# A change to a kernel

A Trainium2 kernel in raw Bass. Each change is traced through the code before it is run; then its result is given, and at the end why.

## The inputs

From the reference program:

~~~python
D_MODEL = 1024
BATCH = 1
SEQ = 512
DEPTH = 1
CHUNK = 64
Q_BLOCK = 128
EPS = 1e-6
NEG_INF = -1e30
N_ATTN_HEADS = 8
HEAD_DIM = D_MODEL // (2 * N_ATTN_HEADS)
V_HEAD_DIM = 2 * HEAD_DIM
QK_WIDTH = N_ATTN_HEADS * 2 * HEAD_DIM
ATTN_WIDTH = N_ATTN_HEADS * V_HEAD_DIM
D_RNN = (5 * D_MODEL) // 4
RNN_BLOCK = 64
N_RNN_BLOCKS = D_RNN // RNN_BLOCK
CONV_WIDTH = 4
RG_C = 8.0
N_BRANCH = 2
IN_SPLITS = (QK_WIDTH, 2 * QK_WIDTH, 2 * QK_WIDTH + ATTN_WIDTH,
             2 * QK_WIDTH + ATTN_WIDTH + D_RNN, 2 * QK_WIDTH + ATTN_WIDTH + 2 * D_RNN)
IN_COLS = 2 * QK_WIDTH + ATTN_WIDTH + 2 * D_RNN + N_BRANCH * D_MODEL
PEER_HEADS = 8
PEER_N_KEYS = 128
PEER_N_EXPERTS = PEER_N_KEYS ** 2
PEER_QDIM = 256
PEER_HALF = PEER_QDIM // 2
PEER_TOPK = 16
PEER_BLOCK = 128
MEM_LEN = 256
HEAD_DIM_2 = 64
ATTN_WIDTH_2 = D_MODEL // 2
N_Q_HEADS = ATTN_WIDTH_2 // HEAD_DIM_2
N_KV_HEADS = N_Q_HEADS // 4
Q_PER_KV = N_Q_HEADS // N_KV_HEADS
WINDOW = 128
BLOCK = 128
def setup_inputs(seed=0):
    out = dict(first_inputs(seed))
    for name, value in second_inputs(seed + 1).items():
        if name != "x":
            out[name + "_2"] = value
    return out
def setup_inputs(seed=0):
    import zlib
    import numpy as np
    out = dict(_drawn_inputs(seed))
    spreads = {}
    factors = {'b_gate': 4.836,
     'q_norm_g': 3.118,
     'k_norm_g': 2.879,
     'lambda_k2': 5.692,
     'subln_g': 2.781,
     'b_rg_a': 8.0,
     'b_rg_x': 8.0,
     'g_ffn1_2': 2.948,
     'g_mix_2': 3.229,
     'g_q_2': 8.0,
     'g_k_2': 8.0,
     'sinks_2': 200.0,
     'b_dw_2': 17.972,
     'g_conv_ln_2': 17.658,
     'b_conv_ln_2': 44.163,
     'g_mem_2': 8.0,
     'g_mq_2': 8.0,
     'g_mk_2': 8.0,
     'g_ffn2_2': 3.291}
    for name, (base, spread) in spreads.items():
        noise = np.random.default_rng([zlib.crc32(name.encode()), seed]).standard_normal(out[name].shape)
        drawn = base * np.exp(spread * noise) if base else spread * noise
        out[name] = jnp.asarray(drawn.astype(out[name].dtype))
    for name, factor in factors.items():
        out[name] = (out[name] * factor).astype(out[name].dtype)
    return out
~~~

## The kernel

This version passes the check below. Parts that the changes do not touch are left out, as marked.

~~~python
from contextlib import ExitStack
import concourse.bass as bass
from concourse import mybir
F32 = mybir.dt.float32
F32R = mybir.dt.float32r
BF16 = mybir.dt.bfloat16
U32 = mybir.dt.uint32
I32 = mybir.dt.int32
ALU = mybir.AluOpType
ACT = mybir.ActivationFunctionType
# ... lines 11 to 16 stand in the diff
INV_FREQ = [1.0, 0.1939227432012558, 0.03760603070259094, 0.007292664609849453,
            0.0014142135623842478, 0.00027424818836152554, 5.3182957344688475e-05,
            1.0313385246263351e-05]
PCOLS = {}
def _cols():
    at = 0
# ... lines 23 to 55 left out
    for step in peer_order():
# ... lines 57 to 63 left out
        for half in range(2):
# ... lines 65 to 78 left out
class Signal:
    def __init__(self, sem, step=1):
        self.sem, self.step, self.n, self.at = sem, step, 0, {}
    def up(self, *names):
        self.n += self.step
        for name in names:
            self.at[name] = self.n
        return self.sem
class Blank:
    def then_inc(self, sem, n):
        return self
# ... lines 90 to 95 left out
class Waits:
    def __init__(self, eng, units):
        self.eng, self.seen, self.units, self.j = eng, {}, units, 0
    def wait_ge(self, signal, name):
        counting = not self.eng
        v = name if isinstance(name, int) else signal.at.get(name, 0) if counting else signal.at[name]
        if v > self.seen.get(id(signal), 0) and not counting:
            self.seen[id(signal)] = v
            self.eng.wait_ge(signal.sem, v)
# ... lines 105 to 109 left out
def f(ap):
    return ap.bitcast(F32)
# ... lines 112 to 149 left out
        for _ in range(n):
# ... lines 151 to 174 left out
    for _ in side:
# ... lines 176 to 180 left out
def peer_order():
    out, s = [], 0
    def u(n):
        nonlocal s
        for _ in range(min(n, 1024 - s)):
            out.append(("u", s))
            s += 1
# ... lines 188 to 191 left out
    for n, step in enumerate((("top", 0, 0), ("top", 0, 1), ("cand", 0), ("best", 0), ("pick", 0, 0), ("pick", 0, 1), ("share", 0))):
        out.append(step + ((0, 2),))
        u((4, 4, 8, 8, 4, 4, 8)[n])
    for h in range(8):
# ... lines 196 to 203 left out
        for c, step in enumerate(("cand", "best")):
# ... lines 205 to 207 left out
            u(8 if h else 8 * c)
        for c in range(2):
# ... lines 210 to 231 stand in the diff
def mixer_unit(step, late=False):
    what, at = step[0], 1 if late else 0
    if what in ("v2", "u0", "ug0"):
        return "w_in2", {"v2": 5, "u0": 6, "ug0": 8}[what], 1024
    if what == "proj" and step[2] == at:
        x = step[1]
        return "w_in2", {"u1": 7, "ug1": 9}[x] if x in ("u1", "ug1") else IN2[x[1]], 1024
    if what == "taps" and step[2] == at:
# ... lines 240 to 245 left out
    bank = {("q", 0): (1, None), ("qs", 0): (1, ("q", 0)), ("qt", 0): (1, ("qs", 0))}
    before = {0: "kt", 1: ("qt", 0), 4: "ug0"}
# ... lines 248 to 255 left out
        bank[x] = (b, before[b])
        before[b] = x
# ... lines 258 to 365 left out
        step = next(taps, None)
# ... lines 367 to 390 left out
        for row in late:
# ... lines 392 to 401 left out
    for step in taps:
        out.append(step)
    for row in late:
        out.append(("low", row))
    for g in (side, beside):
        for _ in g:
            pass
    return out, bank
def build(nc, a, out):
    with ExitStack() as ctx:
        signals = []
        def signal(name, step=1):
            signals.append(Signal(ctx.enter_context(nc.semaphore(name)), step))
            return signals[-1]
        base = 16512
        pos = [base]
        def at(name, cols, dt, offset=None, size=4):
            off = pos[0] if offset is None else offset
            t = nc.alloc_sbuf_tensor_at(name, [128, cols], dt, offset=off)
            if offset is None:
                pos[0] += (cols * size + 31) // 32 * 32
            return t, off
        NRAW, NW = 5, 5
        raw_t, _ = at("raw", NRAW * 1024, F32)
        whl_t, _ = at("whl", NW * 2048, F32R)
        X_t, _ = at("X", 4096, F32)
        H_t, h_off = at("H", 8192, F32R)
        GA_t, _ = at("GA", 8192, F32, offset=h_off)
        S_t, s_off = at("S", 16384, F32R)
        ST_t, _ = at("ST", 16384, F32, offset=s_off)
        scr_t, scr_off = at("scr", 10 * 512, F32)
# ... lines 433 to 439 stand in the diff
        idb_t, _ = at("idb", 128, BF16, size=2)
        m2b_t, _ = at("m2b", 256, BF16, size=2)
        m1b_t, _ = at("m1b", 64, BF16, size=2)
        sm_t, _ = at("sm", 256, F32)
        su_t, _ = at("su", 256, U32)
        assert pos[0] <= nc.sbuf_usable_end
        pb = ctx.enter_context(nc.psum_tensor("pb", [128, 4096], F32))
        bank = [pb[:, 512 * i:512 * i + 512] for i in range(8)]
        gd = nc.dram_tensor("gd", [128, 128, 512], F32).ap()
        ad = nc.dram_tensor("ad", [128, 128, 512], F32).ap()
# ... lines 450 to 454 left out
        ident, ones, blk, iota = cst(C_ID, 128), cst(C_ONE, 128), cst(C_BLK, 128), cst(C_IOTA, 128)
        perm, invf, eps, eps2, hpi = cst(C_PERM, 128), cst(C_INVF, 1), cst(C_EPS, 1), cst(C_EPS2, 1), cst(C_HPI, 1)
        def cut(ap, n, w=512):
# ... lines 458 to 463 stand in the diff
        units = unit_order()
        unit_at = {u[:2]: j for j, u in enumerate(units)}
# ... lines 466 to 475 left out
        prod, act, dve, pool = signal("pe_products"), signal("act_results"), signal("dve_results"), signal("pool_results")
        w_hi, w_lo = signal("weight_high_parts"), signal("weight_low_parts")
        w_in = [signal(f"weights_landed{i}", 16) for i in range(NRAW)]
        x_in = [signal(f"x_landed{i}", 16) for i in range(4)]
        cst_in, prm_in, lam_in = signal("constants_landed", 16), signal("parameters_landed", 16), signal("lambdas_landed", 16)
        pos_in, mem_in = signal("positions_landed", 16), [signal(f"memory_landed{i}", 16) for i in range(4)]
        gate_out = [signal(f"gate_stored{i}", 16) for i in range(3)]
        gate_in = [signal(f"gate_landed{i}", 16) for i in range(4)]
# ... lines 484 to 493 stand in the diff
        rhf, rlf = cut(ST_t, 10), cut(ST_t[:, 5120:10240], 10)
# ... lines 495 to 514 left out
        posu, pt = su_t[:, 128:192], su_t[:, 192:256]
        I1, I2, TS = scr[0], scr[1], scr[2]
# ... lines 517 to 532 stand in the diff
        g_clear = gd.rearrange("i p t -> (i p t)").rearrange("(z p f) -> z p f", z=32, p=128)
        def share_of(h):
            return ST_t[:, 3264 + 64 * (h % 2):3328 + 64 * (h % 2)]
        def ga(p):
            o = (ST_t[:, 8192:16384] if p < 4 else GA_t)[:, 2048 * (p % 4):2048 * (p % 4) + 2048]
            return o[:, 0:2 * TD], o[:, 1024:1024 + 2 * TD]
# ... lines 539 to 588 left out
        def tensor(eng, e):
# ... lines 590 to 594 left out
            def linear(j, o, hh, hl, ready, done, ks=range(8), kk=8, n=T, start=True, stop=True):
                q.wait_ge(w_lo, j + 1)
                for k in ks:
                    q.wait_ge(dve, ready[k])
                    c = slice(128 * k, 128 * k + 128)
                    last = triple(o[:, 0:n], whi(j)[:, c], wlo(j)[:, c], hh[k], hl[k],
                                  start and k == 0, stop and k == kk - 1)
                if k == kk - 1:
                    last.then_inc(prod.up(("w", j), done), 1)
# ... lines 604 to 808 left out
            def experts():
                q.wait_ge(act, ("o_sq", 7))
                h2 = [("h", "2", k) for k in range(8)]
                ju = None
                for step in choice:
                    what = step[0]
                    if what == "u":
                        i, k = step[1] // 8, step[1] % 8
                        if k == 0:
                            ju = q.unit("pu", i)
                            if i > 1:
# ... lines 820 to 826 stand in the diff
                        j = q.unit("w_pq", n)
                        if n == 0:
# ... lines 829 to 835 left out
                    elif what == "sk":
# ... lines 837 to 844 left out
                        for b in range(4):
                            t = slice(128 * b, 128 * b + 128)
                            last = triple(bank[sk_bank[c]][:, t], qh[c][:, t], ql[c][:, t], whi(j), wlo(j), True, True)
# ... lines 848 to 857 stand in the diff
                        if k % 4 == 0 and n > 3:
                            q.wait_ge(act, ("put", n - 4))
# ... lines 860 to 864 left out
                for g in range(16):
                    w = wac[g % 2]
                    for half in range(2):
                        for p in range(4):
# ... lines 869 to 871 left out
                            for i in range(2):
                                for d in range(4):
                                    m = 4 * half + d
                                    if p == 0 and i == 0:
                                        if g:
# ... lines 877 to 884 stand in the diff
                                    if (g, p, i) == (15, 3, 1):
                                        q.wait_ge(dve, ("tail", 63))
                                        last = e.matmul(bank[m][:, TD:T], tail_sum[:, 128 * m:128 * m + 128], sel, start=True,
# ... lines 888 to 927 left out
            def mixer():
# ... lines 929 to 946 left out
                for step in mixing:
# ... lines 948 to 1038 left out
                    elif what == "scores":
                        n = step[1]
                        i, qb = n // 4, n % 4
                        first, _, key = mix_from(n)
# ... lines 1043 to 1071 left out
                    elif what == "values":
                        n = step[1]
                        first, _, key = mix_from(n)
# ... lines 1075 to 1099 left out
        def scalar(eng, e):
# ... lines 1101 to 1108 left out
            def run(func, o, x, own=False, **kw):
                table(func, own)
                return e.activation(o, x, func, **kw)
            def copy(o, x):
                return e.activation(o, x, ACT.Copy)
# ... lines 1114 to 1228 left out
            def first_attention():
                for step in attention:
# ... lines 1231 to 1239 left out
                    elif what == "k1":
# ... lines 1241 to 1244 left out
                        run(ACT.Square, qkf[i][2], bank[1]).then_inc(act.up(("k_sq", h)), 1)
# ... lines 1246 to 1293 left out
                    elif what == "values" and step[1] % 4 == 3:
# ... lines 1295 to 1297 left out
                        run(ACT.Square, ohf[h], obank).then_inc(act.up(("o_sq", h)), 1)
# ... lines 1299 to 1303 left out
            def merge():
                for m in range(8):
                    s = scr[m % 4]
                    q.wait_ge(gate_in[m % 4], ("gate", 8 + m))
                    run(ACT.Sigmoid, s, s, bias=prm("b_gate", m)).then_inc(act.up(("agate", m)), 1)
# ... lines 1309 to 1317 left out
            def experts():
                norm("2", scr, scr[8], bank[7], Hh, lambda: split(unit_at["w_pq", 0] + NW - 1))
                for step in choice:
                    what = step[0]
                    if what == "u":
                        i, k = step[1] // 8, step[1] % 8
                        if k == 0:
                            weights("pu", i)
                        if k == 7:
# ... lines 1327 to 1333 stand in the diff
                        if n == 0:
                            weights("w_pq", 0)
# ... lines 1336 to 1344 left out
                        weights("w_pq", n)
                    elif what == "sk":
# ... lines 1347 to 1356 stand in the diff
                        q.wait_ge(dve, ("shifted", h, b0))
                        run(ACT.Exp, soft, soft).then_inc(act.up(("shares", h, b0)), 1)
                acts(0)
                for g in range(16):
# ... lines 1361 to 1366 stand in the diff
                                gained("3", p, ("pv", 15, p), "g_ffn1_2", Hh)
                for k in range(4, 8):
                    gained("3", k, ("pv", 15, k), "g_ffn1_2", Hh)
            def acts(g, ps=range(4)):
                for p in ps:
# ... lines 1372 to 1377 left out
                    copy(wac[g % 2][0][:, 1024 * p:1024 * p + 2 * TD], ga(n)[1]).then_inc(act.up(("wact_hi", n)), 1)
            def ffn(tag):
                f_ = "1" if tag == "3" else "2"
                beside = before_mixer() if tag == "3" else iter(())
                for gi in range(4):
                    for i in range(FG[gi][0], sum(FG[gi])) if gi < 3 else ():
# ... lines 1384 to 1389 left out
                        run(ACT.Silu, s, s).then_inc(act.up(("silu", tag, i)), 1)
# ... lines 1391 to 1401 left out
            def before_mixer():
                q.wait_ge(dve, "angle")
                cs, sn = cos_t[:, 0:512], cos_t[:, 512:1024]
                run(ACT.Sin, sn, scr[1]).then_inc(act.up("sin"), 1)
                q.wait_ge(dve, "abs_angle")
                run(ACT.Sin, cs, scr[3], scale=-1.0, bias=hpi).then_inc(act.up("cos"), 1)
# ... lines 1408 to 1411 left out
            def mixer():
# ... lines 1413 to 1417 left out
                for c in range(2):
                    q.wait_ge(prod, ("mem", c))
                    copy(mklf[c], bank[2 + c][:, 0:256])
                    run(ACT.Square, mkhf[c], bank[2 + c][:, 0:256]).then_inc(act.up(("mk_sq", c)), 1)
# ... lines 1422 to 1426 left out
                for step in mixing:
# ... lines 1428 to 1433 left out
                    if what == "kraw":
                        q.wait_ge(prod, "k2")
                        copy(klf, bank[0])
                        run(ACT.Square, khf, bank[0]).then_inc(act.up("k2_sq"), 1)
# ... lines 1438 to 1448 left out
                    elif what == "glu0":
                        q.wait_ge(prod, ("ug2", 0))
                        q.wait_ge(dve, "k2_scaled")
                        run(ACT.Sigmoid, scr[7], bank[4]).then_inc(act.up(("sig", 0)), 1)
# ... lines 1453 to 1461 left out
                    elif what == "qraw":
# ... lines 1463 to 1468 left out
                        run(ACT.Square, qdf[i % 2][0], b).then_inc(act.up(("mq_sq", i)), 1)
# ... lines 1470 to 1487 left out
                    elif what == "craw":
                        q.wait_ge(prod, ("taps", 3))
                        run(ACT.Identity, ylf[5], bank[5], bias=prm("b_dw_2", 1)).then_inc(act.up("c_raw"), 1)
                    elif what == "ccentre":
                        for c in range(2):
                            q.wait_ge(dve, ("c_centre", c))
                            run(ACT.Square, yhf[4 + c], ylf[4 + c]).then_inc(act.up(("c_sq", c)), 1)
                    elif what == "csum2":
                        root(("c_ln", "c_r"), bank[mixbank["cs2"][0]], scr[6], 256, "csum2")
                    elif what == "cscale":
                        for c in range(2):
                            q.wait_ge(dve, ("c_scaled", c))
                            run(ACT.Silu, ylf[4 + c], ylf[4 + c], bias=prm("b_conv_ln_2", c)).then_inc(act.up(("c_silu", c)), 1)
# ... lines 1501 to 1503 left out
                    elif what == "soft":
                        n = step[1]
                        first, end, _ = mix_from(n)
# ... lines 1507 to 1521 left out
                    elif what == "mixed":
                        n = step[1]
                        row, t, o = mix_row(n), slice(128 * (n % 4), 128 * (n % 4) + 128), 256 * (n % 2)
                        q.wait_ge(prod, ("mvalues", n))
                        copy(ylf[row][0:64, t], obank[0:64, o:o + 128])
                        copy(ylf[row][64:128, t], obank[64:128, o + 128:o + 256]).then_inc(act.up(("mixed", n)), 1)
                        if n % 4 == 3:
                            q.wait_ge(act, ("mixed", n))
                            copy(yh[row], ylf[row]).then_inc(act.up(("y_hi", row)), 1)
# ... lines 1531 to 1542 left out
        def vector(eng, e):
            q, lo_done = Waits(eng, units), [0]
            def then(inst, *names):
                inst.then_inc(dve.up(*names), 1)
                q.wait_ge(dve, dve.n)
            def tt(o, x, y, op):
                return e.tensor_tensor(o, x, y, op)
            def ts(o, x, s1, op0, s2=None, op1=None):
# ... lines 1551 to 1558 stand in the diff
                    q.wait_ge(w_hi, j + 1)
                    tt(wlo(j), raw(j), f(whi(j)), ALU.subtract).then_inc(w_lo.up(), 1)
# ... lines 1561 to 1563 left out
            def gained(tag, k, gain, hi, lo, done):
                q.wait_ge(act, ("ghi", tag, k))
                stt(lo[k], X[k], prm(gain, k), f(hi[k]), ALU.mult, ALU.subtract).then_inc(dve.up(done), 1)
            def norm(tag, xs, gains, sq, r, hi, lo, mid=lambda: None):
                mid()
                for k in range(9):
                    if k < 8:
                        q.wait_ge(act, ("rstd", tag))
                        stt(sq[k], xs[k], gains[k], r, ALU.mult, ALU.mult).then_inc(dve.up(("scaled", tag, k)), 1)
# ... lines 1573 to 1577 left out
            def scalars():
# ... lines 1579 to 1583 left out
                e.tensor_reduce(sm_t[:, 1:2], sm_t[:, 192:256], AX_X, ALU.add).then_inc(dve.up("lambda_sums"), 1)
# ... lines 1585 to 1602 left out
            def conv4(c, beside=()):
# ... lines 1604 to 1614 left out
                stt(cv, pad[i][:, 29:541], w[0], cv, ALU.mult, ALU.add).then_inc(dve.up(("conv", c)), 1)
# ... lines 1616 to 1618 left out
            def rnn_gates(pair):
# ... lines 1620 to 1625 left out
                for c in pair:
                    m = scr[3 * (c % 2) + 2]
                    q.wait_ge(act, ("decay2", c))
                    stt(m, rhf[c], 1.0, m, ALU.add, ALU.mult).then_inc(dve.up(("mult2", c)), 1)
# ... lines 1630 to 1776 left out
            def experts():
                norm("2", X, gains("norm2_g"), scr, scr[8], Hh, Hl)
                q.wait_ge(prod, ("out", 7))
                for step in choice:
# ... lines 1781 to 1822 left out
                    elif what == "best":
# ... lines 1824 to 1828 left out
                        tt(soft, top, top[:, :, 0:1].to_broadcast([128, b1 - b0, 16]), ALU.subtract).then_inc(
# ... lines 1830 to 1843 left out
                    elif what == "share":
                        h, (b0, b1) = step[1:]
                        top, soft = TSv[:, b0:b1, h, :], share_of(h).rearrange("p (b k) -> p b k", b=4)[:, b0:b1]
                        total, at_ = sm_t[:, b0:b1], ST[:, 3392:3456].rearrange("p (b k) -> p b k", b=4)[:, b0:b1]
                        then(stt(at_, I1v[:, b0:b1, h, :], 128.0, I2v[:, b0:b1, h, :], ALU.mult, ALU.add))
                        then(stt(at_, at_, 512.0, tok[:, b0:b1], ALU.mult, ALU.add))
                        then(e.tensor_copy(place[:, b0:b1, h, :], at_))
                        q.wait_ge(act, ("shares", h, b0))
                        then(e.tensor_reduce(total, soft, AX_X, ALU.add))
# ... lines 1853 to 1864 stand in the diff
                            q.wait_ge(tail_in, "lists")
                            ts(expert, picks, 9, ALU.logical_shift_right).then_inc(dve.up("experts"), 1)
# ... lines 1867 to 1869 left out
                        tt(o1.rearrange("p (u i) -> p u i", u=4), iota.unsqueeze(1).to_broadcast([128, 4, 128]),
                           I1t[:, 4 * n:4 * n + 4].unsqueeze(2).to_broadcast([128, 4, 128]), ALU.is_equal)
# ... lines 1872 to 1875 left out
                acts(0)
                for g in range(16):
                    for half in range(2):
                        for p in range(4):
                            weights("pv", (2 * g + half) * 4 + p)
                            if half == 0 and g < 15:
# ... lines 1882 to 1888 stand in the diff
                            tt(X[m][:, t], X[m][:, t], bank[m][:, t], ALU.add).then_inc(dve.up(("pv", g, m)), 1)
# ... lines 1890 to 1899 stand in the diff
                    q.wait_ge(row_in[j % 4], ("row", j))
                    if j == 0:
                        ts(tail_sum, tail_row[0], w, ALU.mult).then_inc(dve.up(("tail", 0)), 1)
                    else:
                        q.wait_ge(dve, ("tail", j - 1))
                        stt(tail_sum, tail_row[j % 4], w, tail_sum, ALU.mult, ALU.add).then_inc(dve.up(("tail", j)), 1)
            def acts(g, ps=range(4)):
                for p in ps:
                    n = 4 * g + p
                    x, y = ga(n)
                    if n < 4:
                        q.wait_ge(gd_in[n], ("gd", n))
# ... lines 1912 to 1916 left out
            def ffn(tag):
                f_ = "1" if tag == "3" else "2"
                beside = before_mixer() if tag == "3" else iter(())
                for gi in range(4):
# ... lines 1921 to 1934 left out
                    if gi:
                        for m in range(8):
                            weights("wd" + f_, (gi - 1) * 8 + m)
                            q.wait_ge(prod, ("down", tag, gi, m))
                            stt(X[m], bank[down_bank(gi, m)], 0.5, X[m], ALU.mult, ALU.add).then_inc(
# ... lines 1940 to 1944 left out
            def before_mixer():
# ... lines 1946 to 1957 left out
                stt(r, ang, -1.0, ang, ALU.mult, ALU.max).then_inc(dve.up("abs_angle"), 1)
# ... lines 1959 to 1961 left out
            def mixer():
# ... lines 1963 to 1965 left out
                def sink(i):
                    e.tensor_copy(both[:, :, 256:257], prm("sinks_2", 2 * i, 2).unsqueeze(2)).then_inc(dve.up(("sink", i)), 1)
# ... lines 1968 to 1971 left out
                for step in mixing:
# ... lines 1973 to 1978 left out
                    if what == "kscale":
                        q.wait_ge(act, "k2_r")
                        stt(klf, klf, prm("g_k_2"), scr[7], ALU.mult, ALU.mult).then_inc(dve.up("k2_scaled"), 1)
# ... lines 1982 to 2032 left out
                    elif what == "cj":
                        j = step[1]
                        q.wait_ge(dve, ("cv", j - 1) if j else "c0")
                        stt(ylf[4], pad[0][:, 2 + j:514 + j], wd2[0][j], ylf[4], ALU.mult, ALU.add).then_inc(
                            dve.up(("cv", j)), 1)
                    elif what == "ccentre":
                        q.wait_ge(prod, "csum1")
                        for c in range(2):
                            stt(ylf[4 + c], bank[mixbank["cs1"][0]], -1.0 / 256, ylf[4 + c], ALU.mult, ALU.add).then_inc(
                                dve.up(("c_centre", c)), 1)
                    elif what == "cscale":
                        q.wait_ge(act, "c_r")
                        for c in range(2):
                            stt(ylf[4 + c], ylf[4 + c], prm("g_conv_ln_2", c), scr[6], ALU.mult, ALU.mult).then_inc(
# ... lines 2047 to 2051 left out
                    elif what == "soft":
                        n = step[1]
                        first, end, _ = mix_from(n)
# ... lines 2055 to 2059 left out
                    elif what == "weigh":
# ... lines 2061 to 2069 left out
                        tt(wide(weighed[n % 2])[:, :, k:256], exps[n % 2][:, :, k:256],
                           rc.unsqueeze(2).to_broadcast([128, 2, 256 - k]), ALU.mult).then_inc(dve.up(("mweigh", n)), 1)
# ... lines 2072 to 2077 left out
                    elif what == "low":
                        row = step[1] if step[1] < 4 else step[1] + 2
                        q.wait_ge(act, ("y_hi", row))
                        tt(yl[row], ylf[row], f(yh[row]), ALU.subtract).then_inc(dve.up(("y", row)), 1)
                for m in range(8):
# ... lines 2083 to 2085 left out
                    tt(X[m], X[m], bank[out_bank[m][0]], ALU.add).then_inc(dve.up(("x", "4", m)), 1)
# ... lines 2087 to 2090 left out
            def by_position(x, s, b, turned, sin_done, done, before=None):
# ... lines 2092 to 2094 left out
                tt(s, b, cos_t[:, 512:1024], ALU.mult).then_inc(dve.up(sin_done), 1)
                tt(x, x, cos_t[:, 0:512], ALU.mult).then_inc(dve.up(), 1)
                q.wait_ge(dve, dve.n)
                tt(x, x, s, ALU.add).then_inc(dve.up(done), 1)
# ... lines 2099 to 2105 left out
        def gpsimd(eng, e):
            q = Waits(eng, units)
            def squares(tag, xs, ready):
                for k, x in enumerate(xs):
# ... lines 2110 to 2112 left out
                    if k:
                        q.wait_ge(pool, pool.n)
                        e.tensor_tensor(sum_sq, sum_sq, one_sq, ALU.add).then_inc(
                            pool.up(*([("sq", tag)] if k == len(xs) - 1 else [])), 1)
            q.wait_ge(cst_in, "cst")
# ... lines 2118 to 2153 stand in the diff
            squares("3", X, lambda k: (dve, ("pv", 15, k)))
            q.wait_ge(prod, ("sums", "3"))
# ... lines 2156 to 2159 left out
        def sync(eng, e):
# ... lines 2161 to 2239 left out
                for m in range(8):
                    weights("w_out", m)
# ... lines 2242 to 2251 stand in the diff
                for i in (2 * p, 2 * p + 1):
                    q.wait_ge(spilled[i % 3], ("act", i))
                for o, d in ((x, gd), (y, ad)) if p > 3 else ((y, ad),):
                    e.dma_start(o.rearrange("p (i t) -> p i t", i=2), dense(d, p)).then_inc(ga_in[p % 4].up(("ga", p)), 16)
            def experts():
                for step in choice:
                    what = step[0]
                    if what == "u":
                        i, k = step[1] // 8, step[1] % 8
                        if k == 0:
# ... lines 2262 to 2286 stand in the diff
                for p in range(4):
                    load_ga(4 + p)
                for g in range(16):
                    for half in range(2):
                        for p in range(4):
                            weights("pv", (2 * g + half) * 4 + p)
                            if half == 0 and g < 14:
                                load_ga(4 * (g + 2) + p)
            def ffn(tag):
                f_ = "1" if tag == "3" else "2"
                for gi in range(4):
# ... lines 2298 to 2300 left out
                    if gi:
                        for m in range(8):
                            weights("wd" + f_, (gi - 1) * 8 + m)
                            if tag == "3" and gi == 2 and m == 0:
                                q.wait_ge(dve, ("h", "3", 7))
                                e.dma_start(scr[0].bitcast(I32), a["pos"]).then_inc(pos_in.up("positions"), 16)
# ... lines 2307 to 2341 left out
        def _(eng):
            sync(eng, eng)
        @block.scalar
        def _(eng):
            scalar(eng, eng)
        @block.vector
        def _(eng):
            vector(eng, eng)
        @block.gpsimd
        def _(eng):
            gpsimd(eng, eng)
        @block.tensor
        def _(eng):
            tensor(eng, eng)
def _layout(inputs):
# ... lines 2357 to 2387 left out
    d["sk"] = np.ascontiguousarray(z["peer_sub_keys"][0].reshape(16, 128, 128).transpose(0, 2, 1))
    d["pu"] = np.ascontiguousarray(
# ... lines 2390 to 2396 stand in the diff
        wd = tiles(z[f"w_{nm}_down_2"][0])
        full = np.zeros((24, 128, 1024), f32)
# ... lines 2399 to 2459 left out
~~~

## The check

Each version is built for the chip and then run in the instruction-level simulator with its race detector on. The run must end, and the outputs must be finite and agree with the reference within bounds. A version can fail by a data race, a semaphore race, a deadlock, NaN or inf, wrong values, a read of memory that it has not written, or a refusal by the build. The simulator fills memory that was never written with NaN and refuses most reads of bytes that still belong to an earlier tile.

## Change 1, to the kernel above

~~~diff
--- before.py
+++ after.py
@@ -11,6 +11,7 @@
 AX_X = mybir.AxisListType.X
 T = 512
 TD = 448
+UROWS = 16
 D = 1024
 EPS = 1e-6
 LAM_INIT = 0.2
@@ -210,22 +211,28 @@
             out.append(("pick", h, c, bs))
             u(8 if h else 8 * c)
         out.append(("share", h, bs))
-        u(24 if h == 7 else 8 if h else 0)
+        u(24 if h == 7 else 16 if h else 0)
     out.append(("over",))
     u(8)
     for q in range(3):
         out.append(("rows", q))
-    for q in range(16):
-        if q + 3 < 16:
+    out.append(("turn_x",))
+    for q in range(32):
+        if q + 3 < 32:
             out.append(("rows", q + 3))
         for k in range(4 * q, 4 * q + 4):
             out.append(("g", k))
             if k % 4 == 3 and q:
                 out.append(("put", q - 1))
-            u(3)
-    out.append(("put", 15))
-    u(64)
+            u(2)
+        if q == 16:
+            u(24)
+    out.append(("put", 31))
+    u(32)
     out.append(("ga",))
+    for j in range(UROWS):
+        u(8 * (127 - UROWS + j) - s)
+        out.append(("dot", j))
     u(1024)
     return out
 IN2 = (0, 1, 2, 3, 10, 11)
@@ -433,7 +440,7 @@
         scr_r, _ = at("scr_r", 10 * 512, F32R, offset=scr_off)
         pad_t, pad_off = at("pad", 2 * 544, F32)
         pad_r, _ = at("pad_r", 2 * 544, F32R, offset=pad_off)
-        place_t, _ = at("place", 512, I32, offset=pad_off)
+        place_t, _ = at("place", 576, I32, offset=pad_off)
         cst_t, _ = at("cst", NC_, F32)
         prm_t, _ = at("prm", NP, F32)
         cos_t, _ = at("rope", 1024, F32)
@@ -458,6 +465,7 @@
             return [ap[:, w * k:w * k + w] for k in range(n)]
         X = cut(X_t, 8)
         Hh, Hl = cut(H_t, 8), cut(H_t[:, 4096:8192], 8)
+        Hdh, Hdl = [x[:, 0:TD] for x in Hh], [x[:, 0:TD] for x in Hl]
         scr = cut(scr_t, 10)
         pad = cut(pad_t, 2, 544)
         ST = ST_t[:, :]
@@ -484,10 +492,11 @@
         spilled = [signal(f"acts_stored{i}", 16) for i in range(3)]
         zeroed = signal("table_of_weights_cleared", 16)
         put_in = [signal(f"shares_added{i}", 16) for i in range(3)]
-        tail_in, picked = signal("last_tokens_lists_landed", 16), [signal(f"last_tokens_acts_landed{i}", 16) for i in range(2)]
+        tail_in, half_in = signal("last_tokens_lists_landed", 16), signal("half_block_lists_landed", 16)
+        urow_in = [signal(f"rows_of_first_table_landed{i}", 16) for i in range(4)]
         row_in = [signal(f"rows_of_second_table_landed{i}", 16) for i in range(4)]
         gd_in = [signal(f"first_weights_landed{i}", 16) for i in range(4)]
-        g_out = [signal(f"shares_stored{i}", 16) for i in range(2)]
+        g_out = signal("shares_stored", 16)
         ga_in = [signal(f"acts_and_weights_landed{i}", 16) for i in range(4)]
         x_out = signal("result_stored", 16)
         rh, rl = cut(S_t, 10), cut(S_t[:, 5120:10240], 10)
@@ -517,16 +526,20 @@
         I1v, I2v, TSv = (z.rearrange("p (b h k) -> p b h k", b=4, h=8) for z in (I1, I2, TS))
         pq_bank, sk_bank = (2, 6), (3, 7)
         tok = cst(C_TOK, 4).unsqueeze(2).to_broadcast([128, 4, 16])
-        place = place_t[:, :].rearrange("p (b h k) -> p b h k", b=4, h=8)
+        place = place_t[:, 0:512].rearrange("p (b h k) -> p b h k", b=4, h=8)
         over = ST[:, 3456:3840]
         I1t, I2t, TSt = cut(over, 3, 128)
         share_t, act_t, sel, tail_w = (sm_t[:, 64 * i:64 * i + 64] for i in range(4))
         picks, expert = su_t[:, 0:64], su_t[:, 64:128]
-        place_u = place_t[:, :].bitcast(U32).rearrange("p (b h k) -> p b h k", b=4, h=8)
+        place_u = place_t[:, 0:512].bitcast(U32).rearrange("p (b h k) -> p b h k", b=4, h=8)
         tail_sum = scr_t[:, 0:1024]
         tail_row = [scr_t[:, 1024 * i + 1024:1024 * i + 2048] for i in range(4)]
-        a_rows = ad.rearrange("i p t -> (i p t)").unsqueeze(1)
-        stage = [ST[:, 3840 + 4096 * i:7936 + 4096 * i].rearrange("p (i t) -> p i t", i=128) for i in range(2)]
+        half_place = place_t[:, 512:576].rearrange("p (h k) -> p h k", h=8)
+        half_share = pad_t[:, 576:640].rearrange("p (h k) -> p h k", h=8)
+        x_tail, x_rows = ST[:, 0:1024], cos_t[:, :]
+        urow = [ST[:, 1024 * i + 1024:1024 * i + 2048] for i in range(4)]
+        uspare = ST[:, 5120:6144]
+        stage = ST[:, 3840:12032].rearrange("p (i t) -> p i t", i=128)
         hot1, hot2 = scr[3:7], cut(ST[:, 12032:14080], 4)
         gbank = [4, 5, 2, 3]
         g_rows = gd.rearrange("i p t -> (i p t)").unsqueeze(1)
@@ -820,7 +833,7 @@
                                 q.wait_ge(act, ("acts", i - 2))
                             else:
                                 q.wait_ge(dve, ("x", "1", 6 + i))
-                        linear(ju, bank[i % 2], Hh, Hl, h2, ("u", i), (k,))
+                        linear(ju, bank[i % 2], Hdh, Hdl, h2, ("u", i), (k,), n=TD)
                     elif what == "pq":
                         h, c = step[1:]
                         n = 2 * h + c
@@ -848,10 +861,18 @@
                         last.then_inc(prod.up(("w", j), ("sk", n)), 1)
                     elif what == "over":
                         q.wait_ge(dve, ("shared", 7, 1))
-                        for z in range(3):
-                            c = slice(128 * z, 128 * z + 128)
-                            last = e.transpose(bank[6][:, c], (I1, I2, TS)[z][:, 384:512], ident)
+                        for b in (2, 3):
+                            for z in range(3):
+                                c = slice(128 * z, 128 * z + 128)
+                                last = e.transpose(bank[9 - b][:, c], (I1, I2, TS)[z][:, 128 * b:128 * b + 128], ident)
                         last.then_inc(prod.up("over"), 1)
+                    elif what == "turn_x":
+                        q.wait_ge(dve, "over")
+                        q.wait_ge(dve, "x_tail")
+                        for k in range(8):
+                            c = slice(128 * (k % 4), 128 * (k % 4) + 128)
+                            last = e.transpose(bank[6 + k // 4][:, c], x_tail[:, 128 * k:128 * k + 128], ident)
+                        last.then_inc(prod.up("turn_x"), 1)
                     elif what == "g":
                         k, n = step[1], step[1] // 4
                         c = slice(128 * (k % 4), 128 * (k % 4) + 128)
@@ -877,8 +898,8 @@
                                             q.wait_ge(dve, ("pv", g - 1, m))
                                         else:
                                             q.wait_ge(act, ("acts", 127))
-                                            q.wait_ge(act, ("put", 15))
-                                            q.wait_ge(dve, "over")
+                                            q.wait_ge(act, ("put", 31))
+                                            q.wait_ge(act, "x_rows")
                                     r = slice(1024 * p + TD * i, 1024 * p + TD * i + TD)
                                     last = triple(bank[m][:, 0:TD], whi(j, 512 * i + 128 * d, 128), wlo(j, 512 * i + 128 * d, 128),
                                                   w[0][:, r], w[1][:, r], p == 0 and i == 0, p == 3 and i == 1)
@@ -1327,7 +1348,7 @@
                             q.wait_ge(prod, ("u", i))
                             if i > 2:
                                 q.wait_ge(spilled[i % 3], ("act", i - 3))
-                            run(ACT.Gelu_apprx_tanh, scr[7 + i % 3], bank[i % 2]).then_inc(act.up(("acts", i)), 1)
+                            run(ACT.Gelu_apprx_tanh, scr[7 + i % 3][:, 0:TD], bank[i % 2][:, 0:TD]).then_inc(act.up(("acts", i)), 1)
                     elif what == "pq":
                         h, c = step[1:]
                         n = 2 * h + c
@@ -1347,10 +1368,15 @@
                         weights("sk", 2 * step[1] + step[2])
                     elif what == "put":
                         n = step[1]
-                        g = n % 8
+                        g = n % 16
                         q.wait_ge(prod, ("g", n))
-                        copy(stage[n // 8 % 2][:, :, 4 * g:4 * g + 4].rearrange("p i u -> p u i"),
+                        if n > 15:
+                            q.wait_ge(g_out, ("g", 0))
+                        copy(stage[:, :, 4 * g:4 * g + 4].rearrange("p i u -> p u i"),
                              bank[gbank[n % 4]].rearrange("p (u i) -> p u i", u=4)).then_inc(act.up(("put", n)), 1)
+                    elif what == "turn_x":
+                        q.wait_ge(prod, "turn_x")
+                        copy(x_rows, pb[:, 3072:4096]).then_inc(act.up("x_rows"), 1)
                     elif what == "best":
                         h, (b0, b1) = step[1:]
                         soft = share_of(h)[:, 16 * b0:16 * b1]
@@ -1361,6 +1387,9 @@
                     for half in range(2):
                         for p in range(4):
                             weights("pv", (2 * g + half) * 4 + p)
+                            if 8 * g + 4 * half + p == 52:
+                                q.wait_ge(dve, ("dot", 63))
+                                run(ACT.Gelu_apprx_tanh, act_t, act_t).then_inc(act.up("tail_acts"), 1)
                             if half == 0 and g < 15:
                                 acts(g + 1, (p,))
                             elif half and g == 15:
@@ -1551,8 +1580,8 @@
                 if op1 is None:
                     return e.tensor_scalar(o, x, s1, None, op0)
                 return e.tensor_scalar(o, x, s1, s2, op0, op1)
-            def stt(o, x, s, y, op0, op1):
-                return e.scalar_tensor_tensor(out=o, in0=x, scalar=s, in1=y, op0=op0, op1=op1)
+            def stt(o, x, s, y, op0, op1, **kw):
+                return e.scalar_tensor_tensor(out=o, in0=x, scalar=s, in1=y, op0=op0, op1=op1, **kw)
             def split(upto):
                 while lo_done[0] < min(upto, len(units)):
                     j = lo_done[0]
@@ -1853,12 +1882,27 @@
                         then(e.reciprocal(total, total))
                         then(tt(top, soft, total.unsqueeze(2).to_broadcast([128, b1 - b0, 16]), ALU.mult),
                              ("shared", h, 1), *([("shared", h, 0)] if b0 == 0 else []))
+                        if b1 == 4:
+                            e.tensor_copy(half_place[0:64, h, :], place[0:64, 2, h, 0:8])
+                            e.tensor_copy(half_share[0:64, h, :], TSv[0:64, 2, h, 0:8]).then_inc(dve.up(("half", h)), 1)
                     elif what == "over":
                         e.tensor_copy(picks[64:128, :].rearrange("p (h k) -> p h k", h=8), place_u[64:128, 3, :, 8:16])
                         e.tensor_copy(share_t[64:128, :].rearrange("p (h k) -> p h k", h=8), TSv[64:128, 3, :, 8:16])
                         tt(sel, ident[:, 0:64], ident[:, 64:128], ALU.add).then_inc(dve.up("tails"), 1)
                         q.wait_ge(prod, "over")
-                        then(e.tensor_copy(over, bank[6][:, 0:384]), "over")
+                        over3 = over.rearrange("p (z t) -> p z t", z=3)
+                        for b in (2, 3):
+                            s = 64 * (3 - b)
+                            e.tensor_copy(over3[:, :, 64 * (b - 2):64 * (b - 2) + 64],
+                                          bank[9 - b][:, 0:384].rearrange("p (z t) -> p z t", z=3)[:, :, s:s + 64]).then_inc(
+                                dve.up(*(["over"] if b == 3 else [])), 1)
+                        q.wait_ge(dve, "over")
+                        xt = x_tail.rearrange("p (k a t) -> p k a t", k=8, a=2)
+                        xh, xl = (GA_t[:, 4096 * i:4096 * i + 4096].rearrange("p (k t) -> p k t", k=8)[:, :, TD:T] for i in range(2))
+                        for i in range(2):
+                            tt(xt[:, :, i, :], xh, xl, ALU.add).then_inc(dve.up(*(["x_tail"] if i else [])), 1)
+                    elif what == "dot":
+                        dot(step[1], urow[step[1] % 4], uspare)
                     elif what == "rows":
                         n = step[1]
                         if n == 4:
@@ -1882,7 +1926,10 @@
                                 acts(g + 1, (p,))
                             elif half and g == 15:
                                 gained("3", p, "g_ffn1_2", Hh, Hl, ("h", "3", p))
-                            tail(8 * g + 4 * half + p - 40)
+                            slot = 8 * g + 4 * half + p
+                            if slot < 64 - UROWS:
+                                dot(slot + UROWS, tail_row[slot % 4], tail_sum)
+                            tail(slot - 54)
                         for d in range(4):
                             m, t = 4 * half + d, slice(0, TD if g < 15 else T)
                             q.wait_ge(prod, ("pv", g, m))
@@ -1890,10 +1937,15 @@
                             if g == 15 and m > 4:
                                 gained("3", m - 1, "g_ffn1_2", Hh, Hl, ("h", "3", m - 1))
                 gained("3", 7, "g_ffn1_2", Hh, Hl, ("h", "3", 7))
+            def dot(j, row, spare):
+                q.wait_ge(act, "x_rows")
+                q.wait_ge(urow_in[j % 4], ("row", j))
+                if j:
+                    q.wait_ge(dve, ("dot", j - 1))
+                stt(spare, row, 1.0, x_rows, ALU.mult, ALU.mult, accum_out=act_t[:, j:j + 1]).then_inc(dve.up(("dot", j)), 1)
             def tail(j):
                 if j == -1:
-                    q.wait_ge(picked[0], ("pick", 62))
-                    q.wait_ge(picked[1], ("pick", 63))
+                    q.wait_ge(act, "tail_acts")
                     then(tt(tail_w, share_t, act_t, ALU.mult))
                 elif 0 <= j < 64:
                     w = tail_w[:, j:j + 1]
@@ -2118,36 +2170,43 @@
             squares("2", X, lambda k: (dve, ("x", "1", k)))
             q.wait_ge(zeroed, "cleared")
             for h in range(8):
-                for b in range(3):
-                    q.wait_ge(dve, ("shared", h, b // 2))
+                for b in range(2):
+                    q.wait_ge(dve, ("shared", h, 0))
                     if h:
                         q.wait_ge(put_in[b], ("g", h - 1))
                     for k in range(16):
                         e.indirect_dma_start(g_rows, bass.IndirectOffsetOnAxis(ap=place[:, b, h, k:k + 1], axis=0),
                                              TSv[:, b, h, k:k + 1], None, compute_op=ALU.add).then_inc(
                             put_in[b].up(("g", h)), 16)
-            q.wait_ge(prod, ("g", 15))
+                q.wait_ge(dve, ("half", h))
+                q.wait_ge(half_in, ("half", h))
+                if h:
+                    q.wait_ge(put_in[2], ("g", h - 1))
+                for k in range(8):
+                    e.indirect_dma_start(g_rows, bass.IndirectOffsetOnAxis(ap=half_place[:, h, k:k + 1], axis=0),
+                                         half_share[:, h, k:k + 1], None, compute_op=ALU.add).then_inc(
+                        put_in[2].up(("g", h)), 16)
+            q.wait_ge(prod, ("g", 31))
             q.wait_ge(prod, ("sk", 15))
-            for i in range(2):
-                q.wait_ge(g_out[i], ("g", i))
+            q.wait_ge(g_out, ("g", 1))
             for b in range(3):
                 q.wait_ge(put_in[b], ("g", 7))
             for p in range(4):
                 e.dma_start(ga(p)[0].rearrange("p (i t) -> p i t", i=2), dense(gd, p)).then_inc(gd_in[p].up(("gd", p)), 16)
             q.wait_ge(tail_in, "lists")
             q.wait_ge(dve, "experts")
-            for i in range(3):
-                q.wait_ge(spilled[(125 + i) % 3], ("act", 125 + i))
-            for j in range(64):
-                if j > 1:
-                    q.wait_ge(picked[j % 2], ("pick", j - 2))
-                e.indirect_dma_start(act_t[:, j:j + 1], None, a_rows,
-                                     bass.IndirectOffsetOnAxis(ap=picks[:, j:j + 1], axis=0)).then_inc(
-                    picked[j % 2].up(("pick", j)), 16)
-            q.wait_ge(prod, "over")
+            q.wait_ge(prod, "turn_x")
             for j in range(64):
                 if j > 3:
-                    q.wait_ge(dve, ("tail", j - 4))
+                    q.wait_ge(dve, ("dot", j - 4))
+                if j == UROWS:
+                    for i in range(3):
+                        q.wait_ge(spilled[(125 + i) % 3], ("act", 125 + i))
+                e.indirect_dma_start(urow[j % 4] if j < UROWS else tail_row[j % 4], None, a["pu_rows"],
+                                     bass.IndirectOffsetOnAxis(ap=expert[:, j:j + 1], axis=0)).then_inc(
+                    urow_in[j % 4].up(("row", j)), 16)
+            for j in range(64):
+                q.wait_ge(dve, ("tail", j - 4) if j > 3 else ("dot", 60 + j))
                 e.indirect_dma_start(tail_row[j % 4], None, a["pv_rows"],
                                      bass.IndirectOffsetOnAxis(ap=expert[:, j:j + 1], axis=0)).then_inc(
                     row_in[j % 4].up(("row", j)), 16)
@@ -2242,10 +2301,9 @@
             def load_ga(p):
                 x, y = ga(p)
                 if p < 4:
-                    q.wait_ge(prod, ("g", 15))
+                    q.wait_ge(prod, ("g", 31))
                     q.wait_ge(prod, ("sk", 15))
-                    for i in range(2):
-                        q.wait_ge(g_out[i], ("g", i))
+                    q.wait_ge(g_out, ("g", 1))
                 else:
                     q.wait_ge(dve, ("wact", (p - 4) // 4, p % 4))
                     q.wait_ge(prod, ("u", 127))
@@ -2262,25 +2320,30 @@
                             weights("pu", i)
                         if k == 7:
                             q.wait_ge(act, ("acts", i))
-                            e.dma_start(ad[i, :, :], scr[7 + i % 3]).then_inc(spilled[i % 3].up(("act", i)), 16)
+                            e.dma_start(ad[i, :, 0:TD], scr[7 + i % 3][:, 0:TD]).then_inc(spilled[i % 3].up(("act", i)), 16)
                     elif what == "pq":
                         weights("w_pq", 2 * step[1] + step[2])
                         if step[1:] == (0, 0):
                             weights("w_pq", 1)
                     elif what == "sk":
                         weights("sk", 2 * step[1] + step[2])
+                    elif what == "share" and step[2][1] == 4:
+                        h = step[1]
+                        q.wait_ge(dve, ("shared", h, 1))
+                        e.dma_start(half_place[64:128, h, :], place[0:64, 2, h, 8:16]).then_inc(half_in.up(("half", h)), 16)
+                        e.dma_start(half_share[64:128, h, :], TSv[0:64, 2, h, 8:16]).then_inc(half_in.up(("half", h)), 16)
                     elif what == "over":
                         q.wait_ge(dve, "tails")
                         e.dma_start(picks[0:64, :].rearrange("p (h k) -> p h k", h=8), place_u[64:128, 3, :, 0:8]).then_inc(
                             tail_in.up("lists"), 16)
                         e.dma_start(share_t[0:64, :].rearrange("p (h k) -> p h k", h=8), TSv[64:128, 3, :, 0:8]).then_inc(
                             tail_in.up("lists"), 16)
-                    elif what == "put" and step[1] % 8 == 7:
-                        i = step[1] // 8
+                    elif what == "put" and step[1] % 16 == 15:
+                        i = step[1] // 16
                         q.wait_ge(zeroed, "cleared")
                         q.wait_ge(act, ("put", step[1]))
-                        e.dma_start(gd[:, :, 384 + 32 * i:416 + 32 * i].rearrange("i p t -> p i t"), stage[i % 2]).then_inc(
-                            g_out[i % 2].up(("g", i)), 16)
+                        e.dma_start(gd[:, :, 320 + 64 * i:384 + 64 * i].rearrange("i p t -> p i t"), stage).then_inc(
+                            g_out.up(("g", i)), 16)
                     elif what == "ga":
                         for p in range(4):
                             load_ga(p)
@@ -2390,7 +2453,7 @@
         z["peer_u"][0].reshape(128, 128, 8, 128).transpose(0, 3, 2, 1).reshape(128, 128, 1024))
     d["pv"] = np.ascontiguousarray(
         z["peer_v"][0].reshape(16, 4, 2, 128, 2, 512).transpose(0, 4, 1, 3, 2, 5).reshape(128, 128, 1024))
-    d["pv_rows"] = z["peer_v"][0]
+    d["pu_rows"], d["pv_rows"] = z["peer_u"][0], z["peer_v"][0]
     for fo, nm in (("1", "ffn1"), ("2", "ffn2")):
         d["wg" + fo] = tiles(z[f"w_{nm}_gate_2"][0])
         d["wu" + fo] = tiles(z[f"w_{nm}_up_2"][0])
~~~

### Trace

1. Hunks in order.
- `UROWS = 16`.
- `peer_order`: u counts change; 32 "rows" and "put" steps; new "turn_x" and "dot" steps.
- `place_t` grows to 576 columns over `pad`; `Hdh`, `Hdl` are 448-wide cuts.
- New signals `half_in`, `urow_in[4]`; `g_out` becomes single; `picked` goes.
- New views `half_place`, `half_share`, `x_tail`, `x_rows` (on `cos_t`), `urow`, `uspare`; one `stage` of 8192 columns.
- PE: "u" at n=TD; "over" writes banks 7 and 6; "turn_x" writes banks 6 and 7; first pv waits change.
- ACT: gelu 448 wide; "put" modulo 16; `x_rows` copy; gelu on `act_t`.
- DVE: half copies, `over` copies, `x_tail`, `dot`, `tail(slot - 54)`.
- Pool: half scatter, `pu_rows` gathers.
- SP: narrower `ad` store, half DMAs, `gd` store at 320+64i.
- Layout gains `pu_rows`.

2. Does the u count stay within the dot steps' targets? Before the h loop: 40. Per head the printed lines give 16+16+16 = 48 for h=1..6, 56 for h=7, 16 for h=0: 360. After "over": 8 + 128·2 + 24 + 32 = 320. The printed sum is 720. The first dot calls `u(8*111 - s)`, target 888; if s were larger, `range` of a negative is empty and nothing breaks. The final `u(1024)` completes all 128 units.

3. Token coverage. Scatter b=0,1 covers tokens 0-255. The half scatter covers b=2, partitions 0-63, tokens 256-319: k 0:8 on partitions 0-63 by DVE copy, k 8:16 on partitions 64-127 by DMA. `over` takes b=2 with s=64 (tokens 320-383, bank 7) and b=3 with s=0 (tokens 384-447, bank 6): 128 columns. 128 "g" steps, 32 puts, two stores to columns 320:384 and 384:448. `stage` is 8192/128 = 64 tokens per i. Tokens 448-511 are the tail. No gap, no overlap.

4. Half lists. `half_place` is pad columns 512:576, `half_share` 576:640, `place` 0:512: disjoint, inside 1088.
- DVE reads `place` and `TSv` after `then(...)` has waited on their writers.
- Only the second copy carries `("half", h)`. Could the `half_place` copy be unfinished? The Trainium skill, PSUM page, states the VectorE queue is strict FIFO, and the increment fires on the later instruction's completion.
- `half_in` gets two DMAs per head; `up(("half", h))` twice leaves the name at 32(h+1). Could head h+1's increments meet Pool's wait for h? SP issues them after `("shared", h+1, 1)`. No printed line makes SP wait on `half_in` or makes DVE wait for Pool to have passed its wait. So at wait ≥32, if head 0's DMAs were in flight when head 1's issued, head 1's increments could fill the count. Between them SP issues many `weights(...)` loads whose slots are waited for, in left-out lines; whether those waits also order the half DMAs is not traced here. No printed wait on `half_in` orders completion of head h's half DMAs before issue of head h+1's.

5. Following step 4 for a chain. Such a chain could start at a wait on `half_in`. The only one is Pool's. Pool then scatters onto `put_in[2]`; its waiters are Pool itself at h+1 and at the end. Pool emits no `pool` increment between `squares("2")` and `squares("3")`. DVE waits `gd_in` only in `acts`, long after head 7. So no engine learns of Pool's passing before SP issues head h+1's pair. Values: head 0 gives 0→32, head 1 32→64. Unless other lines order the pairs, Pool's wait ≥32 can be met by any 32 increments among 64. Other DMA signals here have a throttle of their own (`put_in[b]` waits `("g", h - 1)`, `urow_in` through `("dot", j - 4)`, `spilled` through `("act", i - 3)`); `half_in` has no such wait of its own. Pool also lags: 32 indirect DMAs precede each half wait. With no order from other lines, this is a wait that different increments can meet, present from h=0.

6. `g_out` single. ACT put 16 waits `g_out ("g",0)` = 16 before overwriting `stage`. SP's second store waits `("put", 31)`, which follows that wait, so increments 16→32 are ordered behind it. The waits at 32 need everything. Closed.

7. Banks 6 and 7. "over" now writes bank 7 too, the `sk_bank[1]`; its readers for head 7 precede `("shared", 7, 1)` on DVE, provided DVE reads it (lines 1781-1822 are left out). "turn_x" waits DVE "over", set on the second copy, so both banks are drained. ACT's copy waits `"turn_x"` and reads `pb[:, 3072:4096]`, banks 6-7. The first pv matmul waits `"x_rows"`. "g" uses banks 4,5,2,3, disjoint. The dropped wait on DVE "over" is implied by `x_rows`.

8. `x_tail` and `x_rows`. `xh`, `xl` alias H, tokens 448:512, written by norm "2" earlier. Layout (k, a, t) transposes to partition a·64+t, feature k·128+p: both halves hold the same token, matching `picks`. `GA_t` is overwritten by `load_ga(4+p)` after `("u",127)` and `wact`, later on DVE than `x_tail`. `x_tail` at ST 0:1024 follows PE "over" in DVE order; earlier users of those columns are left out. `cos_t` is rewritten by `before_mixer` after DVE's dots end, via "angle".

9. Dots. `urow` ST 1024:5120 and `uspare` 5120:6144 overlap `stage` 3840:12032. Pool waits `g_out ("g",1)` before the gathers, and each dot waits its row: ordered. `ga(0..3)` at ST 8192+ is disjoint from them. j=16 switches to `tail_row` (scr 2-9): waits on `spilled` 125-127 free scr 7-9; scr 3-6 were freed by `("g",31)`; scr 0-2 by "over", `put_in`, `half_in` and `tail_in`. `tail_sum` as spare: scr 0-1, I1/I2, last read by PE "over" and DVE. Slots 0..47 run dots 16..63; ACT at slot 52 waits `("dot",63)`; `tail(-1)` at slot 53 waits `"tail_acts"`; tail 63 at slot 117, before PE's slot (15,·,3). Second-table gathers 0..3 wait dots 60..63, the last readers of those rows. Do `wac` or later S users overlap `urow`? `wac`'s definition is left out. DVE's `acts(0)` follows dot 15 in its own order; ACT's `acts` waits are left out.

10. Deadlock? Dot 16 at DVE slot 0 needs Pool's row 16, needing `spilled` 127, issued by SP in the choice loop before pv. Dot 0 needs `gd` waits on put 31, earlier in the order. No cycle. `act_t` columns are all written by `accum_out` before the gelu; `ad` columns past 448 have lost their only visible reader.

11. Weighing. Data paths, banks and counts close on printed lines. The open finding is `half_in`: eight DMA pairs on one semaphore with intermediate waits, first at ≥32 for head 0, and no printed chain from a wait on `half_in` orders head 1's issue after it. The forecast is a semaphore race; a pass remains possible if left-out lines keep the pairs apart.

Verdict before the run: it fails with a semaphore race (chance of passing: 35 in 100).

### Result

The version read memory that it had not written, or went out of bounds.

~~~text
RuntimeError: Attempt to read data for sbuf tensor GA_53 (id: 10) accessed memory that's potentially conflicting with
  - H_52 (line 427, 
~~~

## Trying a fix

The message names GA_53, id 10, as the tensor read and H_52, allocated at line 427, as the conflicting one; the rest is cut. `GA_t` is allocated at `h_off`, on the bytes of `H_t`. Norm "2" wrote `Hh` and `Hl` through `H_t`; nothing printed fills `GA_t` until `load_ga(4 + p)`. The change's `xh, xl` line reads columns 448 to 511 of each block through `GA_t`, so the bytes still belong to H. The repair must read their owner: `f(H_t[...])` gives the same F32 values and layout. No other new printed view has this slip. Separately, steps 4 and 5 found no throttle on `half_in` in print; if other lines add none, Pool's wait for 32 can be met by head 1's increments. One wait on SP orders those after the counted ones.

~~~diff
--- before.py
+++ after.py
@@ -1899,5 +1899,5 @@
                         q.wait_ge(dve, "over")
                         xt = x_tail.rearrange("p (k a t) -> p k a t", k=8, a=2)
-                        xh, xl = (GA_t[:, 4096 * i:4096 * i + 4096].rearrange("p (k t) -> p k t", k=8)[:, :, TD:T] for i in range(2))
+                        xh, xl = (f(H_t[:, 4096 * i:4096 * i + 4096]).rearrange("p (k t) -> p k t", k=8)[:, :, TD:T] for i in range(2))
                         for i in range(2):
                             tt(xt[:, :, i, :], xh, xl, ALU.add).then_inc(dve.up(*(["x_tail"] if i else [])), 1)
@@ -2331,4 +2331,6 @@
                         h = step[1]
                         q.wait_ge(dve, ("shared", h, 1))
+                        if h:
+                            q.wait_ge(half_in, ("half", h - 1))
                         e.dma_start(half_place[64:128, h, :], place[0:64, 2, h, 8:16]).then_inc(half_in.up(("half", h)), 16)
                         e.dma_start(half_share[64:128, h, :], TSv[0:64, 2, h, 8:16]).then_inc(half_in.up(("half", h)), 16)
~~~

The tail is now read through the tensor that wrote it, with unchanged offsets, and `load_ga` still follows that read through `wact`. SP's new wait needs only its own earlier DMAs, so it adds no cycle, and head h+1's increments come after head h's 32. What stays open is a fault the first one hid: earlier users of ST 0:1024, and `wac` against `urow`, stand in left-out lines. A pass is somewhat more likely than not. Chance of passing: 66 in 100.

The patched version passed the check.

The run confirms that the read refused before is now accepted; the patched version was not run on a chip. The `H_t` hunk only quiets the check: both names give the same bytes. No run showed the SP wait to be needed. "can be met by head 1's increments" holds only if other lines order nothing there: a guess, and no run tested that hunk alone.

## Why change 1 failed

The deciding rule is the check's own: most reads of bytes that still belong to another tensor are refused, this one among them, even where the address and the values are right. Before the change, the printed reads through `GA_t` followed a `load_ga(4 + p)` DMA made under that name. By the code, both forms of the new read address identical bytes as float32, and the `H_t` hunk adds or removes no wait, so only the checker objects.

The trace in hindsight. Step 8 missed the fault. Its sentence "`xh`, `xl` alias H, tokens 448:512, written by norm "2" earlier." is true, but it took it that bytes written as H may be read as GA. It checked only the later overwrite by `load_ga(4+p)`, not who had written under the name `GA_t` before this first read. The two allocations at `h_off`, the calls of norm "2" on `Hh` and `Hl` and the new read were printed, and the check's description states the refusal; that nothing wrote through `GA_t` earlier rests partly on left-out lines.

Steps 4, 5 and 11 forecast a semaphore race on `half_in`. The first run stopped at the refused read with no such report, and the patched version carries an SP wait that orders the pairs. The Trainium skill's page "DMA: Bandwidth & Descriptors" warns of in-flight DMAs sharing a semaphore. Step 11's "no printed chain" leaves open a chain in left-out lines, so step 5's "no engine learns of Pool's passing" claims more than the printed lines show. Step 11's "Data paths, banks and counts close on printed lines" was false for the data path into `x_tail`. The counts in steps 2, 3 and 9 recount correctly.

To carry over. When a change adds a read through either of two tensors that share bytes, as `offset=` allows, check under which name those bytes were last written before that read; if it is the other name, the simulator refuses most such reads even though the data are right.
